# A change to a kernel

A Trainium2 kernel in Tile for eight cores. Each change is traced through the code before it is run; then its result is given, and at the end why.

## The inputs

From the reference program:

~~~python
D_MODEL = 1024
BATCH = 1
SEQ = 1024
DEPTH = 1
CHUNK = 64
HEAD_DIM = 64
RWKV_HEADS = 8
D_RWKV = RWKV_HEADS * HEAD_DIM
SB_HEADS = 8
D_SB = SB_HEADS * HEAD_DIM
DECAY_LORA = 64
AAA_LORA = 64
GATE_LORA = 128
D_FF = 4 * D_MODEL
Q_BLOCK = 128
DEEPNORM_ALPHA = (2.0 * DEPTH) ** 0.25
DEEPNORM_BETA = (8.0 * DEPTH) ** -0.25
LN_EPS = 1e-5
ADALN_EPS = 1e-6
GN_EPS = 64e-5
RW_SIZES = (D_RWKV, D_RWKV, D_RWKV, DECAY_LORA, AAA_LORA, GATE_LORA)
REST_SIZES = (D_SB, D_SB, D_SB, D_MODEL, D_MODEL)
D_SHIFT = sum(RW_SIZES)
D_IN = D_SHIFT + sum(REST_SIZES)
kernel_name = 'rwkv7_stickbreaking_hybrid_deepnorm_adaln'
~~~

The reference program's inputs, by name, type and shape, before any split over the cores:

~~~text
x: bfloat16 [1, 1024, 1024]
c: bfloat16 [1, 1024]
w_ada: bfloat16 [1, 1024, 6144]
b_ada: bfloat16 [1, 6144]
w_in: bfloat16 [1, 1024, 5376]
mu_shift: bfloat16 [1, 1792]
rw_w0: bfloat16 [1, 512]
rw_w2: bfloat16 [1, 64, 512]
rw_a0: bfloat16 [1, 512]
rw_a2: bfloat16 [1, 64, 512]
rw_g2: bfloat16 [1, 128, 512]
rw_kk: bfloat16 [1, 512]
rw_ka: bfloat16 [1, 512]
rw_rk: bfloat16 [1, 8, 64]
rw_gn_g: bfloat16 [1, 512]
rw_gn_b: bfloat16 [1, 512]
w_branch_a: bfloat16 [1, 512, 1024]
w_branch_b: bfloat16 [1, 512, 1024]
w_out: bfloat16 [1, 1024, 1024]
ln1_g: bfloat16 [1, 1024]
ln1_b: bfloat16 [1, 1024]
w_ff1: bfloat16 [1, 1024, 4096]
b_ff1: bfloat16 [1, 4096]
w_ff2: bfloat16 [1, 4096, 1024]
b_ff2: bfloat16 [1, 1024]
ln2_g: bfloat16 [1, 1024]
ln2_b: bfloat16 [1, 1024]
~~~

## The kernel

This version passes the check below.

~~~python
import math
from concourse import bass, mybir
BF = mybir.dt.bfloat16
F32 = mybir.dt.float32
ACT = mybir.ActivationFunctionType
ALU = mybir.AluOpType
ALL = ("core_a", "core_b", "hbm")
GROUPS = [list(range(8))]
ALPHA = 2.0 ** 0.25
def input_shard_spec():
    h = (None, ALL)
    return {
        "w_ada": (None, None, ALL),
        "b_ada": h,
        "rw_w0": h,
        "rw_a0": h,
        "rw_kk": h,
        "rw_ka": h,
        "rw_gn_g": h,
        "rw_gn_b": h,
        "rw_rk": (None, ALL, None),
        "rw_w2": (None, None, ALL),
        "rw_a2": (None, None, ALL),
    }
def kernel(tc, ins, outs):
    nc = tc.nc
    V, S, G, T, Q = nc.vector, nc.scalar, nc.gpsimd, nc.tensor, nc.sync
    out = outs[0]
    pid_q = Q.partition_id()
    pid_v = V.partition_id()
    pid_g = G.partition_id()
    from contextlib import ExitStack
    es = ExitStack()
    P = es.enter_context(tc.sbuf_pool(name="persist", bufs=1))
    WP = es.enter_context(tc.sbuf_pool(name="wts", bufs=14))
    PSP = es.enter_context(tc.psum_pool(name="psp", bufs=1))
    H = ExitStack()
    PH = H.enter_context(tc.sbuf_pool(name="ph", bufs=1))
    def psum(tag, n):
        def f(shape=(128, 512), dt=F32):
            return PSP.tile(list(shape), dt, name=tag, tag=tag, bufs=n)
        return f
    ps, sb_ps, po_ps, pg_ps = psum("ps", 4), psum("sb", 2), psum("po", 1), psum("pg", 1)
    def wt():
        return WP.tile([128, 2048], BF, name="w", tag="w")
    def mm(o, l, r, start=True, stop=True):
        return T.matmul(o, lhsT=l, rhs=r, start=start, stop=stop)
    def after(b, a):
        tc.add_manual_dep(b.ins, a.ins.name,
                          mybir.DependencyInfo(mybir.DependencyClass.NoSync, mybir.DependencyReason.DATA),
                          reason="act tables")
    pt_ = lambda nm, shape=(128, 128), dt=BF: P.tile(list(shape), dt, name=nm)
    A = ExitStack()
    PA = A.enter_context(tc.sbuf_pool(name="pa", bufs=1))
    xin = ins["x"][0]
    c_col = PA.tile([128, 8], BF, name="c_col")
    S.dma_start(c_col[:], ins["c"][0].rearrange("(k p) -> p k", p=128))
    b_row = PA.tile([1, 768], BF, name="b_row")
    S.dma_start(b_row[:], ins["b_ada"][:, :])
    chain_ = []
    def load(dst, src):
        i = Q.dma_start(dst, src)
        if len(chain_) >= 3:
            tc.add_manual_dep(i.ins, chain_[-3].ins.name,
                              mybir.DependencyInfo(mybir.DependencyClass.Sync, mybir.DependencyReason.DATA),
                              reason="few loads in flight")
        chain_.append(i)
    xo = pt_("xo", (128, 1024))
    wada = []
    wa_src = ins["w_ada"][0].rearrange("(kb p) n -> p kb n", p=128)
    for i in range(4):
        t = wt()
        tv = t[:, 0:1536].rearrange("p (a b) -> p a b", a=2)
        load(tv, wa_src[:, 2 * i:2 * i + 2, :])
        wada.append(tv)
        if i == 0:
            load(xo[:], xin[bass.ds(pid_q * 128, 128), :])
    xt = []
    for i in range(8):
        t = PA.tile([128, 1024], BF, name=f"x{i}")
        load(t[:], xin[i * 128:(i + 1) * 128, :])
        xt.append(t)
    W = ins["w_in"][0].rearrange("(kb p) n -> p kb n", p=128)
    wh = PH.tile([128, 8, 8, 64], BF, name="wh")
    RG, KG, VG, WG, AG_, VS, QS, KS = range(8)
    load(wh[:, :, WG:AG_ + 1, :].rearrange("p k a b -> p k (a b)"), W[:, :, 1536:1664])
    for g, off in ((KG, 512), (RG, 0), (VG, 1024), (QS, 1792), (KS, 2304), (VS, 2816)):
        load(wh[:, :, g, :], W[:, :, bass.ds(pid_q * 64 + off, 64)])
    ident, ones, negTi, negones = pt_("ident"), pt_("ones"), pt_("negTi"), pt_("negones")
    B16, mD, mT16, o32, o64, bones = pt_("B16"), pt_("mD"), pt_("mT16"), pt_("o32"), pt_("o64"), pt_("bones")
    mS, mneg, zeros, aIh, aIl = pt_("mS"), pt_("mneg"), pt_("zeros"), pt_("aIh"), pt_("aIl")
    sel = pt_("sel", (4, 2))
    m3 = pt_("m3", (128, 384))
    I2 = pt_("I2", (128, 64))
    rmask = pt_("rmask", (128, 512))
    neghalf = pt_("neghalf", (128, 8), F32)
    ebias = pt_("ebias", (128, 1), F32)
    V.memset(ebias[:], 12.0 * math.log(2.0))
    V.memset(neghalf[:], -0.5)
    V.memset(zeros[:], 0.0)
    G.memset(ones[:], 1.0)
    G.memset(ident[:], 1.0)
    G.affine_select(ident[:], ident[:], [[-1, 128]], ALU.is_equal, 0.0, base=0, channel_multiplier=1)
    V.tensor_tensor(sel[:], ident[0:4, 0:2], ident[0:4, 2:4], op=ALU.add)
    pw = pg_ps()
    wrm = PA.tile([128, 512], BF, name="wrm")
    V.memset(wrm[:], 0.0)
    for _ in range(9):
        mm(pw[:], zeros[:], wrm[:])
    prow = pt_("prow", (10, 64))
    mu3 = ins["mu_shift"][0, 0:1536].rearrange("(g h d) -> g h d", g=3, h=8)
    G.dma_start(prow[0:3, :].unsqueeze(1), mu3[:, bass.ds(pid_g, 1), :])
    G.dma_start(prow[3:5, :], ins["mu_shift"][0, 1536:1664].rearrange("(a d) -> a d", a=2))
    def rstd(var, eps, pool, name):
        ve = pool.tile([128, 1], F32, name=name + "e", tag=name + "e")
        rs = pool.tile([128, 1], F32, name=name + "r", tag=name + "r")
        V.tensor_scalar(ve[:], var, eps, None, op0=ALU.add)
        G.tensor_tensor(rs[:], ve[:], neghalf[:, 0:1], op=ALU.pow)
        return rs[:]
    def stats(src, name, eps, pool):
        st = pool.tile([128, 2, 6], F32, name=name + "s", tag=name + "s")
        mv = pool.tile([128, 2], F32, name=name + "m", tag=name + "m")
        for j in range(2):
            V.bn_stats(st[:, j, :], src(j))
        V.bn_aggr(mv[:], st[:].rearrange("p a b -> p (a b)"))
        return mv[:, 0:1], rstd(mv[:, 1:2], eps, pool, name)
    th = PA.tile([128, 8], F32, name="th")
    S.activation(th[:], c_col[:], ACT.Tanh, scale=0.5)
    sc_ = PA.tile([128, 8], F32, name="sc_")
    V.tensor_scalar(sc_[:], th[:], 0.5, 0.5, op0=ALU.mult, op1=ALU.add)
    silu = PA.tile([128, 8], BF, name="silu")
    V.tensor_tensor(silu[:], sc_[:], c_col[:], op=ALU.mult)
    st0 = PA.tile([128, 2, 6], F32, name="st0")
    mv0 = PA.tile([128, 2], F32, name="mv0")
    ve0 = PA.tile([128, 1], F32, name="ve0")
    for j in range(2):
        V.bn_stats(st0[:, j, :], xo[:, 512 * j:512 * j + 512])
    V.bn_aggr(mv0[:], st0[:].rearrange("p a b -> p (a b)"))
    V.tensor_scalar(ve0[:], mv0[:, 1:2], 1e-6, None, op0=ALU.add)
    G.tensor_tensor(mv0[:, 1:2], ve0[:], neghalf[:, 0:1], op=ALU.pow)
    hl = PA.tile([128, 4], BF, name="hl")
    V.tensor_copy(hl[:, 0:2], mv0[:])
    V.tensor_tensor(hl[:, 2:4], mv0[:], hl[:, 0:2], op=ALU.subtract)
    prw = pg_ps((4, 128))
    i_prw = mm(prw[:], hl[:], ident[:])
    srow = PA.tile([4, 128], BF, name="srow")
    i_srow = V.tensor_copy(srow[:], prw[:])
    pr0, pr1 = ps(), ps()
    for kb in range(8):
        w = wada[kb // 2][:, kb % 2, :]
        i_g = mm(pr0[0:1, :], silu[:, kb:kb + 1], w[:, 0:512], kb == 0, kb == 7)
        i_h = mm(pr1[0:1, 0:256], silu[:, kb:kb + 1], w[:, 512:768], kb == 0, kb == 7)
        if kb >= 6:
            after(i_g, i_prw)
            after(i_h, i_prw)
    arow = PA.tile([1, 768], BF, name="arow")
    after(V.tensor_tensor(arow[:, 0:512], pr0[0:1, :], b_row[:, 0:512], op=ALU.add), i_srow)
    after(V.tensor_tensor(arow[:, 512:768], pr1[0:1, 0:256], b_row[:, 512:768], op=ALU.add), i_srow)
    ada = PA.tile([1, 8, 768], BF, name="ada")
    srows = PA.tile([4, 8, 128], BF, name="srows")
    with tc.collective(replica_groups=GROUPS, shared_outs=[srows[:], ada[:]], sems=2) as cc:
        inc = cc.remote_dma_broadcast_einops(srows[:], srow[:], remote_sem=cc.sems[0], repeat="R p f -> S p R f")
        inc2 = cc.remote_dma_broadcast_einops(ada[:], arow[:], remote_sem=cc.sems[1], repeat="R p f -> S p R f")
        cc.wait_inc(cc.sems[0], inc, acquire=[srows[:]])
        cc.wait_inc(cc.sems[1], inc2, acquire=[ada[:]])
    adaf = ada[:].rearrange("p r f -> p (r f)")
    w2, a2 = pt_("w2"), pt_("a2")
    for t, nm in ((w2, "rw_w2"), (a2, "rw_a2")):
        V.memset(t[:], 0.0)
        for hf in range(2):
            S.dma_start(t[64 * hf:64 * hf + 64, 64 * hf:64 * hf + 64], ins[nm][0])
    for j, nm in enumerate(("rw_w0", "rw_a0", "rw_kk", "rw_ka", "rw_rk")):
        S.dma_start(prow[5 + j:6 + j, :], ins[nm][0] if nm == "rw_rk" else ins[nm][:, :])
    hT = PH.tile([128, 8, 1026], BF, name="hT")
    G.memset(hT[:, :, 0:2], 0.0)
    cols = pt_("cols", (128, 48), F32)
    pst = pg_ps((128, 8, 2))
    for i in range(8):
        mm(pst[:, i, :], srows[:, i, :], sel[:])
    sts = PA.tile([128, 8, 2], F32, name="sts")
    V.tensor_copy(sts[:], pst[:])
    pc = pg_ps()
    for j in range(16):
        mm(pc[:, j:j + 1], adaf[:, j * 128:(j + 1) * 128], ones[0:1, 0:1])
    V.tensor_copy(cols[:, 0:8], pc[:, 0:8])
    V.tensor_scalar(cols[:, 8:16], pc[:, 8:16], 1.0, None, op0=ALU.add)
    for hf in range(2):
        mk = (lambda q: ps((128, 2, 512), BF)) if hf == 0 else \
             (lambda q: (sb_ps, sb_ps, po_ps, pg_ps)[q]((128, 2, 512), BF))
        tb = [mk(q) for q in range(4)]
        for i4 in range(4):
            i = 4 * hf + i4
            for _ in range(3 if i < 4 else 0):
                mm(pw[:], zeros[:], xt[i][:, 0:512])
            V.tensor_scalar(xt[i][:], xt[i][:], sts[:, i, 0:1], sts[:, i, 1:2], op0=ALU.subtract, op1=ALU.mult)
            for kb in range(8):
                T.transpose(tb[kb // 2][:, kb % 2, i4 * 128:(i4 + 1) * 128], xt[i][:, kb * 128:(kb + 1) * 128],
                            ident[:])
        for kb in range(8):
            dst = hT[:, kb, 2 + 512 * hf:514 + 512 * hf]
            src = tb[kb // 2][:, kb % 2, :]
            if kb // 2 % 2:
                V.tensor_scalar(dst, src, cols[:, 8 + kb:9 + kb], cols[:, kb:kb + 1], op0=ALU.mult, op1=ALU.add)
            else:
                S.activation(dst, src, ACT.Identity, bias=cols[:, kb:kb + 1], scale=cols[:, 8 + kb:9 + kb])
    pc2 = pg_ps()
    for j in range(24, 40):
        mm(pc2[:, j:j + 1], adaf[:, j * 128:(j + 1) * 128], ones[0:1, 0:1])
    V.tensor_copy(cols[:, 24:32], pc2[:, 24:32])
    V.tensor_scalar(cols[:, 32:40], pc2[:, 32:40], 1.0, None, op0=ALU.add)
    gb = {}
    for nm, off, sc in (("g1", 2048, 0.5), ("g2", 5120, 1.0)):
        t = pt_(nm, (128, 1024))
        for n in range(2):
            p = po_ps()
            mm(p[:], ones[0:1, :], adaf[:, off + n * 512:off + (n + 1) * 512])
            S.activation(t[:, n * 512:(n + 1) * 512], p[:], ACT.Copy, scale=sc)
        gb[nm] = t
    pp = pg_ps((64, 10), BF)
    T.transpose(pp[:], prow[:], ident[0:10, 0:10])
    pcol = pt_("pcol", (128, 20), F32)
    for hf in range(2):
        V.tensor_copy(pcol[64 * hf:64 * hf + 64, 0:10], pp[:])
    MU = {RG: 0, KG: 1, VG: 2, WG: 3, AG_: 4}
    W0H, A0H, KKC, KAH, RKC, OMU, NKK, OKA = 10, 11, 7, 12, 9, 13, 18, 19
    V.tensor_scalar(pcol[:, 10:12], pcol[:, 5:7], 0.5, None, op0=ALU.mult)
    V.tensor_scalar(pcol[:, 12:13], pcol[:, 8:9], 0.5, None, op0=ALU.mult)
    V.tensor_scalar(pcol[:, 13:18], pcol[:, 0:5], -1.0, 1.0, op0=ALU.mult, op1=ALU.add)
    V.tensor_scalar(pcol[:, 18:19], pcol[:, 7:8], -1.0, None, op0=ALU.mult)
    V.tensor_scalar(pcol[:, 19:20], pcol[:, 12:13], -1.0, 1.0, op0=ALU.mult, op1=ALU.add)
    rkb = pt_("rkb", (128, 1))
    V.tensor_copy(rkb[:], pcol[:, 9:10])
    pcv = lambda j: pcol[:, j:j + 1]
    wzg = pt_("wzg", (128, 8, 128))
    Q.dma_start(wzg[:], W[:, :, 1664:1792])
    muzg = pt_("muzg", (128, 1))
    Q.dma_start(muzg[:], ins["mu_shift"][0, 1664:1792].unsqueeze(1))
    g2w = pt_("g2w", (128, 512))
    Q.dma_start(g2w[:], ins["rw_g2"][0])
    gts = []
    for kb in range(8):
        t = wt()
        Q.dma_start(t[:], W[:, kb, 3328:5376])
        gts.append(t)
    gng, gnb = pt_("gng", (128, 64)), pt_("gnb", (128, 64))
    Q.dma_start(gng[:], ins["rw_gn_g"][0:1, :].to_broadcast([128, 64]))
    Q.dma_start(gnb[:], ins["rw_gn_b"][0:1, :].to_broadcast([128, 64]))
    bff1r = pt_("bff1r", (32, 128))
    Q.dma_start(bff1r[:], ins["b_ff1"][0].rearrange("(f p) -> f p", p=128))
    wbr, wo = {}, []
    for nm in ("w_branch_b", "w_branch_a"):
        wbr[nm] = []
        for i in range(2):
            t = wt()
            tv = t[:].rearrange("p (a n) -> p a n", a=2)
            Q.dma_start(tv, ins[nm][0, 256 * i:256 * i + 256, :].rearrange("(a p) n -> p a n", a=2))
            wbr[nm] += [tv[:, 0, :], tv[:, 1, :]]
    for i in range(4):
        t = wt()
        tv = t[:].rearrange("p (a n) -> p a n", a=2)
        Q.dma_start(tv, ins["w_out"][0, 256 * i:256 * i + 256, :].rearrange("(a p) n -> p a n", a=2))
        wo.append(tv)
    V.memset(bones[:], 0.0)
    V.memset(bones[0:64, 0:64], 1.0)
    V.memset(bones[64:128, 64:128], 1.0)
    V.memset(rmask[:], 1.0)
    V.memset(rmask[:].rearrange("p (c t) -> p c t", t=64)[:, :, 0:1], 0.0)
    V.tensor_copy(I2[0:64, :], ident[0:64, 0:64])
    V.tensor_copy(I2[64:128, :], ident[64:128, 64:128])
    a_hi = 1.1875
    V.tensor_scalar(aIh[:], ident[:], a_hi, None, op0=ALU.mult)
    V.tensor_scalar(aIl[:], ident[:], ALPHA - a_hi, None, op0=ALU.mult)
    G.memset(negones[:], -1.0)
    G.affine_select(mS[:], ones[:], [[1, 128]], ALU.is_gt, 0.0, base=0, channel_multiplier=-1)
    G.affine_select(negTi[:], negones[:], [[-1, 128]], ALU.is_ge, 0.0, base=0, channel_multiplier=1)
    V.tensor_scalar(mneg[:], mS[:], 30000.0, -30000.0, op0=ALU.mult, op1=ALU.add)
    V.tensor_tensor(m3[:, 128:256], mS[:], bones[:], op=ALU.mult)
    V.tensor_tensor(m3[:, 0:128], m3[:, 128:256], ident[:], op=ALU.add)
    V.tensor_copy(m3[:, 256:384], m3[:, 0:128])
    b3 = lambda t: t[:].rearrange("p (a b) -> p a b", b=16)
    G.affine_select(b3(B16), b3(ones), [[-16, 8], [0, 16]], ALU.is_ge, 0.0, base=0, channel_multiplier=1)
    G.affine_select(b3(B16), b3(B16), [[16, 8], [0, 16]], ALU.is_ge, 0.0, base=15, channel_multiplier=-1)
    G.affine_select(mD[:], B16[:], [[-1, 128]], ALU.is_gt, 0.0, base=0, channel_multiplier=1)
    V.tensor_tensor(mT16[:], B16[:], mS[:], op=ALU.mult)
    for tl, n in ((o32, 32), (o64, 64)):
        h = n // 2
        v = tl[:].rearrange("p (a b) -> p a b", b=n)
        o = ones[:].rearrange("p (a b) -> p a b", b=n)
        G.affine_select(v, o, [[-n, 128 // n], [0, n]], ALU.is_ge, 0.0, base=0, channel_multiplier=1)
        G.affine_select(v, v, [[n, 128 // n], [0, n]], ALU.is_ge, 0.0, base=h - 1, channel_multiplier=-1)
        G.memset(v[:, :, 0:h], 0.0)
    A.close()
    B = ExitStack()
    PB = B.enter_context(tc.sbuf_pool(name="pb", bufs=1, reuse_waits="tile"))
    bt = lambda nm, shape=(128, 512), dt=BF, tag=None, bufs=None: PB.tile(list(shape), dt, name=nm, tag=tag or nm, bufs=bufs)
    tmp = lambda nm: bt(nm, tag="tmp", bufs=26)
    tf = lambda nm: bt(nm, dt=F32, tag="tf", bufs=4)
    def zfold(g):
        z = ps()
        for kb in range(8):
            for hf in range(2):
                mm(z[64 * hf:64 * hf + 64, :], wh[:, kb, g, :], hT[:, kb, 2 + 512 * hf:514 + 512 * hf],
                   kb == 0, kb == 7)
        return z
    def zmix(g, nm):
        z = zfold(g)
        zs = bt(nm + "z", (128, 514), tag="zz", bufs=2)
        S.copy(zs[:, 2:514], z[:])
        m = tmp(nm)
        S.activation(m[:], z[:], ACT.Identity, scale=pcv(OMU + MU[g]))
        V.memset(zs[0:64, 1:2], 0.0)
        V.tensor_copy(zs[64:128, 1:2], z[0:64, 511:512])
        d = tmp(nm + "d")
        V.tensor_scalar(d[:], zs[:, 1:513], pcv(MU[g]), None, op0=ALU.mult)
        V.tensor_tensor(m[:], d[:], m[:], op=ALU.add)
        return m
    cE = math.exp(-0.5)
    c8 = lambda t: t[:].rearrange("p (c t) -> p c t", c=8)
    j4 = lambda t: t[:].rearrange("p (j t) -> p j t", j=4)
    q4 = lambda ap: ap.rearrange("p j (a t) -> p j a t", a=2)
    def lora(wm, src):
        u = ps()
        mm(u[:], wm[:], src[:])
        return u
    wmix = zmix(WG, "zw")
    tw = tmp("tw")
    S.activation(tw[:], wmix[:], ACT.Tanh)
    amix = zmix(AG_, "za")
    u = lora(w2, tw)
    ld = tf("ld")
    S.activation(ld[:], u[:], ACT.Tanh, bias=pcv(W0H), scale=0.5)
    V.tensor_scalar(ld[:], ld[:], -0.5 * cE, -0.5 * cE, op0=ALU.mult, op1=ALU.add)
    cum = tf("cum")
    V.tensor_tensor_scan(cum[:], rmask[:], ld[:], 0.0, op0=ALU.mult, op1=ALU.add)
    u = lora(a2, amix)
    ta = tmp("ta")
    last_tanh = S.activation(ta[:], u[:], ACT.Tanh, bias=pcv(A0H), scale=0.5)
    kmix = zmix(KG, "k")
    ksq = tmp("ksq")
    S.activation(ksq[:], kmix[:], ACT.Square, scale=pcv(KKC))
    ss = ps()
    mm(ss[:], bones[:], ksq[:])
    ssm = tf("ssm")
    V.tensor_scalar(ssm[:], ss[:], 1e-24, None, op0=ALU.max)
    e1 = bt("e1", (128, 8, 66))
    em = tmp("em")
    V.memset(e1[:, :, 1:2], 1.0)
    S_exps = [S.activation(e1[:, :, 2:66], c8(cum), ACT.Exp), S.activation(em[:], cum[:], ACT.Exp, scale=-1.0)]
    i_ln = S.activation(ssm[:], ssm[:], ACT.Ln, scale=float(2 ** 24))
    for e_ in S_exps + [last_tanh]:
        after(i_ln, e_)
    rn = tmp("rn")
    S_exps.append(S.activation(rn[:], ssm[:], ACT.Exp, bias=ebias[:], scale=-0.5))
    e1i = e1[:, :, 2:66].rearrange("p (j a) t -> p j a t", a=2)
    e1x = e1[:, :, 1:65].rearrange("p (j a) t -> p j a t", a=2)
    kkn = tmp("kkn")
    V.tensor_scalar(kkn[:], kmix[:], pcv(NKK), None, op0=ALU.mult)
    V.tensor_tensor(kkn[:], kkn[:], rn[:], op=ALU.mult)
    ar = tmp("ar")
    V.tensor_scalar(ar[:], ta[:], -0.5, -0.5, op0=ALU.mult, op1=ALU.add)
    AR = bt("AR", (128, 4, 2, 128))
    V.tensor_tensor(q4(AR[:, :, 0, :]), q4(j4(kkn)), e1x, op=ALU.mult)
    V.tensor_tensor(ar[:], kkn[:], ar[:], op=ALU.mult)
    bti, kti = bt("bti"), bt("kti")
    V.tensor_tensor(bti[:], ar[:], em[:], op=ALU.mult)
    tk = tmp("tk")
    V.tensor_scalar(tk[:], ta[:], pcv(KAH), pcv(OKA), op0=ALU.mult, op1=ALU.add)
    kp = tmp("kp")
    V.tensor_tensor(kp[:], tk[:], kmix[:], op=ALU.mult)
    V.tensor_tensor(kti[:], kp[:], em[:], op=ALU.mult)
    rmix = zmix(RG, "r")
    V.tensor_tensor(q4(AR[:, :, 1, :]), q4(j4(rmix)), e1i, op=ALU.mult)
    vmix = zmix(VG, "v")
    qT = bt("qT", (128, 1024))
    kT = bt("kT", (128, 1024))
    G.memset(qT[64:128, :], 0.0)
    G.memset(kT[64:128, :], 0.0)
    for hf in range(2):
        z = sb_ps()
        for kb in range(8):
            mm(z[:], wh[:, kb, QS:KS + 1, :].rearrange("p a b -> p (a b)"), hT[:, kb, 2 + 512 * hf:514 + 512 * hf],
               kb == 0, kb == 7)
        S.activation(qT[0:64, 512 * hf:512 * hf + 512], z[0:64, :], ACT.Copy, scale=0.125)
        S.copy(kT[0:64, 512 * hf:512 * hf + 512], z[64:128, :])
    vsz = zfold(VS)
    vsT = tmp("vsT")
    S.copy(vsT[:], vsz[:])
    hown = pt_("hown", (128, 8, 130))
    V.tensor_copy(hown[:], hT[:, :, bass.ds(pid_v * 128, 130)])
    pbf = pg_ps((128, 32), BF)
    T.transpose(pbf[:], bff1r[:], ident[0:32, 0:32])
    bff1 = pt_("bff1", (128, 32), F32)
    V.tensor_copy(bff1[:], pbf[:])
    sgm = pt_("sgm", (128, 16, 128))
    for f4 in range(4):
        p = pg_ps((128, 4, 128))
        for q in range(4):
            f = 4 * f4 + q
            for kb in range(8):
                mm(p[:, q, :], gts[kb][:, f * 128:(f + 1) * 128], hown[:, kb, 2:130], kb == 0, kb == 7)
        S.copy(sgm[:, 4 * f4:4 * f4 + 4, :], p[:])
    pz = pg_ps()
    for kb in range(8):
        mm(pz[:, 0:129], wzg[:, kb, :], hown[:, kb, 1:130], kb == 0, kb == 7)
    zgs = bt("zgs", (128, 129), F32)
    S.copy(zgs[:], pz[:, 0:129])
    muzf = bt("muzf", (128, 1), F32)
    V.tensor_copy(muzf[:], muzg[:])
    zgd = bt("zgd", (128, 128), F32)
    G.tensor_tensor(zgd[:], zgs[:, 0:128], zgs[:, 1:129], op=ALU.subtract)
    V.scalar_tensor_tensor(zgd[:], zgd[:], muzf[:], zgs[:, 1:129], op0=ALU.mult, op1=ALU.add)
    def sgz_tail(dep):
        a_ = S.activation(zgd[:], zgd[:], ACT.Tanh, scale=0.5)
        after(a_, dep)
        sgz = bt("sgz", (128, 128))
        V.tensor_scalar(sgz[:], zgd[:], 0.5, 0.5, op0=ALU.mult, op1=ALU.add)
        gT = pt_("gT", (64, 8, 128))
        for q in range(2):
            pgt = sb_ps((128, 4, 128))
            for h in range(4):
                mm(pgt[0:64, h, :], g2w[:, (4 * q + h) * 64:(4 * q + h + 1) * 64], sgz[:])
            S.copy(gT[:, 4 * q:4 * q + 4, :], pgt[0:64, :, :])
        for h in range(2):
            sl_ = sgm[:, 8 * h:8 * h + 8, :]
            after(S.activation(sl_, sl_, ACT.Tanh, scale=0.5), dep)
        return gT
    for w in wo:
        G.tensor_tensor(w, w, gb["g1"][:].unsqueeze(1).to_broadcast([128, 2, 1024]), op=ALU.mult)
    PTb = e1[:, :, 65:66].to_broadcast([128, 8, 64])
    diagP = bt("diagP", (128, 8, 64))
    rk_ = tmp("rk_")
    V.tensor_tensor(rk_[:], rmix[:], kp[:], op=ALU.mult)
    def tmaj(src, dsts, mk=ps, eng="s"):
        tp = mk((128, 4, 2, 64), BF)
        for j in range(4):
            T.transpose(tp[:, j, :, :].rearrange("p a b -> p (a b)"), src(j), ident[:])
        for (pa_, pb_), d in dsts:
            o, i = d, tp[pa_:pb_, :, :, :].rearrange("p j h d -> p h j d")
            if eng == "v":
                V.tensor_copy(o, i)
            else:
                S.copy(o, i)
    blk = lambda t: (lambda j: t[:, j * 128:(j + 1) * 128])
    G3 = bt("G3", (128, 8, 384))
    A32 = bt("A32", (128, 8, 128))
    A64 = bt("A64", (128, 8, 128))
    bc4 = lambda m: m[:].unsqueeze(1).to_broadcast([128, 4, 128])
    m2 = lambda nm: bt(nm, (128, 4, 128), tag="tmp", bufs=26)
    hp_ = lambda hf: slice(64 * hf, 64 * hf + 64)
    Dm, DT, N1, raw = [0, 0], [0, 0], [0, 0], [0, 0]
    for hf in range(2):
        hp = hp_(hf)
        pd, pba = ps((128, 4, 128)), ps((128, 4, 128))
        for j in range(4):
            mm(pba[:, j, :], bti[hp, j * 128:(j + 1) * 128], AR[hp, j, 0, :])
        for j in range(4):
            mm(pd[:, j, :], AR[hp, j, 0, :], bti[hp, j * 128:(j + 1) * 128])
        DT[hf], Dm[hf], N1[hf], raw[hf] = m2("DT"), m2("Dm"), m2("N1"), m2("raw")
        V.tensor_tensor(DT[hf][:], pba[:], bc4(mT16), op=ALU.mult)
        V.tensor_tensor(Dm[hf][:], pd[:], bc4(mD), op=ALU.mult)
        S.copy(raw[hf][:], pba[:])
        V.tensor_tensor(N1[hf][:], DT[hf][:], bc4(ident), op=ALU.add)
    for hf in range(2):
        h4 = slice(4 * hf, 4 * hf + 4)
        G.tensor_tensor(A32[:, h4, :], raw[hf][:], bc4(o32), op=ALU.mult)
    for hf in range(2):
        h4 = slice(4 * hf, 4 * hf + 4)
        G.tensor_tensor(A64[:, h4, :], raw[hf][:], bc4(o64), op=ALU.mult)
    G.tensor_tensor(diagP[:], I2[:].unsqueeze(1).to_broadcast([128, 8, 64]), PTb, op=ALU.mult)
    bst, kst = tmp("bst"), tmp("kst")
    G.tensor_tensor(c8(bst), c8(bti), PTb, op=ALU.mult)
    G.tensor_tensor(c8(kst), c8(kti), PTb, op=ALU.mult)
    Rt = bt("Rt", (128, 2, 4, 128))
    Bp = bt("Bp", (128, 2, 4, 2, 64))
    Kp = bt("Kp", (128, 2, 4, 2, 64))
    Vr = bt("Vr", (128, 2, 4, 64))
    Vs = bt("Vs", (128, 2, 4, 64))
    for t in (Bp, Kp):
        G.memset(t[0:64, :, :, 1, :], 0.0)
        G.memset(t[64:128, :, :, 0, :], 0.0)
    R = Rt[:].rearrange("p h j d -> p (h j) d")
    Vr8 = Vr[:].rearrange("p h j d -> p (h j) d")
    Vs8 = Vs[:].rearrange("p h j d -> p (h j) d")
    def bmm(lhs, rhs, nm, add=None, dst=None):
        res = []
        for hf in range(2):
            o = dst[:, 4 * hf:4 * hf + 4, :] if dst is not None else m2(nm)[:]
            p = ps((128, 4, 128))
            pe_add = add is not None and hf == 1
            if pe_add:
                mm(p[:], ident[:], add[hf][:], True, False)
            for j in range(4):
                mm(p[:, j, :], lhs[hf][:, j, :], rhs[hf][:, j, :], not pe_add, not pe_add or j == 3)
            if hf == 1:
                S.copy(o, p[:])
            elif add is not None:
                V.tensor_tensor(o, p[:], add[hf][:], op=ALU.add)
            else:
                V.tensor_copy(o, p[:])
            res.append(o)
        return res
    sp2 = lambda t: [t[:, 0:4, :], t[:, 4:8, :]]
    D2 = bmm(DT, Dm, "D2")
    D2T = bmm(Dm, DT, "D2T")
    N2 = bmm(D2, N1, "N2", add=N1)
    D4 = bmm(D2T, D2, "D4")
    D4T = bmm(D2, D2T, "D4T")
    tmaj(blk(vmix), [((0, 128), Vr[:])])
    for tau in range(8):
        hf, j = divmod(tau, 4)
        hp = hp_(hf)
        pg = ps((128, 384))
        mm(pg[:, 0:128], bti[hp, j * 128:(j + 1) * 128], AR[hp, j, 1, :])
        mm(pg[:, 128:384], kti[hp, j * 128:(j + 1) * 128], AR[hp, j, :, :].rearrange("p a t -> p (a t)"))
        V.tensor_tensor(G3[:, tau, :], pg[:], m3[:], op=ALU.mult)
    tmaj(lambda j: AR[:, j, 0, :], [((0, 128), Rt[:, :, :, 0:64])])
    N3 = bmm(D4, N2, "N3", add=N2)
    D8 = bmm(D4T, D4, "D8")
    pv = ps((128, 8, 64))
    for tau in range(8):
        mm(pv[:, tau, :], G3[:, tau, 128:256], Vr8[:, tau, :])
    S.copy(R[:, :, 64:128], pv[:])
    Nt = bt("Nt", (128, 8, 128))
    N = bmm(D8, N3, "N4", add=N3, dst=Nt)
    A32s, A64s, Rs = sp2(A32), sp2(A64), sp2(R)
    r1 = bmm(N, Rs, "r1")
    r2 = bmm(A32s, r1, "r2", add=Rs)
    tmaj(blk(bst), [((0, 64), Bp[0:64, :, :, 0, :]), ((64, 128), Bp[64:128, :, :, 1, :])])
    tmaj(blk(kst), [((0, 64), Kp[0:64, :, :, 0, :]), ((64, 128), Kp[64:128, :, :, 1, :])])
    r3 = bmm(N, r2, "r3")
    r4 = bmm(A64s, r3, "r4", add=Rs)
    bon = bt("bon", (128, 8), F32)
    yb = bt("yb", (128, 8, 64))
    for hf in range(2):
        pbn = ps()
        for j in range(4):
            mm(pbn[:, j:j + 1], rk_[64 * hf:64 * hf + 64, j * 128:(j + 1) * 128], rkb[64 * hf:64 * hf + 64, :])
        S.copy(bon[:, 4 * hf:4 * hf + 4], pbn[:, 0:4])
    G.tensor_tensor(yb[:], Vr8, bon[:].unsqueeze(2).to_broadcast([128, 8, 64]), op=ALU.mult)
    G.tensor_tensor(yb[:], yb[:], gnb[:].unsqueeze(1).to_broadcast([128, 8, 64]), op=ALU.add)
    r5 = bmm(N, r4, "r5")
    r6 = bmm(A32s, r5, "r6", add=r4)
    WU = bt("WU", (128, 8, 128))
    bmm(N, r6, "WU", dst=WU)
    QT = bt("QT")
    PhiT = bt("PhiT", (128, 4, 2, 64))
    Phi0 = bt("Phi0", (128, 4, 64))
    Psi = bt("Psi", (128, 4, 2, 64), F32)
    Psb = bt("Psb", (128, 4, 64))
    P2T = bt("P2T", (128, 4, 64))
    Ps2 = bt("Ps2", (128, 4, 64), F32)
    X = bt("X", (128, 4, 2, 64))
    G.memset(X[0:64, 0, 0, :], 0.0)
    dP = diagP[:].rearrange("p (j a) d -> p j a d", a=2)
    for hf in range(2):
        hp = hp_(hf)
        pphi = ps((128, 4, 2, 64))
        pph0 = ps((128, 4, 64))
        ppsi = ps((128, 4, 2, 64))
        for j in range(4):
            tau = 4 * hf + j
            mm(pphi[hp, j, :, :].rearrange("p a d -> p (a d)"), WU[:, tau, 0:64],
               Bp[:, hf, j, :, :].rearrange("p a d -> p (a d)"))
            mm(pph0[hp, j, :], Bp[:, hf, j, 0, :], WU[:, tau, 0:64])
            for a in range(2):
                mm(ppsi[hp, j, a, :], Bp[:, hf, j, a, :], WU[:, tau, 64:128], True, False)
                mm(ppsi[hp, j, a, :], Kp[:, hf, j, a, :], Vr8[:, tau, :], False, True)
        V.tensor_tensor(PhiT[hp], pphi[hp], dP[hp], op=ALU.add)
        V.tensor_tensor(Phi0[hp], pph0[hp], dP[hp, :, 0, :], op=ALU.add)
        S.copy(Psb[hp], ppsi[hp, :, 0, :])
        S.copy(Psi[hp], ppsi[hp])
        p2 = ps((128, 2, 4, 64))
        for j in range(4):
            mm(p2[hp, 0, j, :], Phi0[hp, j, :], PhiT[hp, j, 1, :])
            mm(p2[hp, 1, j, :], PhiT[hp, j, 1, :], Psb[hp, j, :])
        S.copy(P2T[hp], p2[hp, 0])
        V.tensor_tensor(Ps2[hp], p2[hp, 1], Psi[hp, :, 1, :], op=ALU.add)
    for hf in range(2):
        hp = hp_(hf)
        pq = ps()
        for j in range(4):
            mm(pq[hp, j * 128:(j + 1) * 128], WU[:, 4 * hf + j, 0:64], G3[:, 4 * hf + j, 0:128])
        V.tensor_tensor(j4(QT)[hp], j4(pq)[hp], AR[hp, :, 1, :], op=ALU.add)
    send_y = bt("send_y", (64, 8, 128))
    send_o = bt("send_o", (64, 8, 128))
    recv_y = pt_("recv_y", (64, 8, 128))
    recv_o = pt_("recv_o", (64, 8, 128))
    for hf in range(2):
        hp = hp_(hf)
        py = pg_ps((128, 4, 64))
        mm(py[:], zeros[:], AR[:, 0, 0, :].unsqueeze(1).to_broadcast([128, 2, 128]), True, False)
        for j in range(4):
            tau = 4 * hf + j
            mm(py[:, j, :], G3[:, tau, 0:128], WU[:, tau, 64:128], False, False)
            mm(py[:, j, :], G3[:, tau, 256:384], Vr8[:, tau, :], False, False)
        for j in range(4):
            p = 4 * hf + j
            nh, nj = divmod(p + 1, 4)
            np_ = hp_(nh)
            if p == 0:
                V.tensor_copy(X[0:64, 1, 0, :], Ps2[0:64, 0, :])
            elif p < 7:
                px = ps((128, 64))
                mm(px[hp, :], P2T[hp, j, :], X[hp, j, 0, :])
                V.tensor_tensor(X[np_, nj, 0, :], px[hp, :], Ps2[hp, j, :], op=ALU.add)
            px = ps((128, 64))
            mm(px[hp, :], PhiT[hp, j, 0, :], X[hp, j, 0, :])
            V.tensor_tensor(X[hp, j, 1, :], px[hp, :], Psi[hp, j, 0, :], op=ALU.add)
            for a in range(2):
                mm(py[64 * a:64 * a + 64, j, :], QT[hp, j * 128 + a * 64:j * 128 + a * 64 + 64], X[hp, j, a, :],
                   False, j == 3)
        st = bt("gs", (128, 4, 6), F32, bufs=2)
        mv = bt("gm", (128, 4, 2), F32, bufs=2)
        for j in range(4):
            V.bn_stats(st[:, j, :], py[:, j, :])
        for j in range(4):
            V.bn_aggr(mv[:, j, :], st[:, j, :])
        ve = bt("ge", (128, 4), F32, bufs=2)
        rs = bt("gr", (128, 4), F32, bufs=2)
        V.tensor_scalar(ve[:], mv[:, :, 1], 64e-5, None, op0=ALU.add)
        G.tensor_tensor(rs[:], ve[:], neghalf[:, 0:4], op=ALU.pow)
        yc = bt("yc", (128, 4, 64), F32, bufs=2)
        yn = bt("yn", (128, 4, 64), bufs=2)
        for j in range(4):
            V.scalar_tensor_tensor(yc[:, j, :], py[:, j, :], mv[:, j, 0:1], gng[:], op0=ALU.subtract, op1=ALU.mult)
        pt = ps((64, 4, 128), BF)
        for j in range(4):
            V.scalar_tensor_tensor(yn[:, j, :], yc[:, j, :], rs[:, j:j + 1], yb[:, 4 * hf + j, :],
                                   op0=ALU.mult, op1=ALU.add)
            T.transpose(pt[:, j, :], yn[:, j, :], ident[:])
        V.tensor_copy(send_y[:, 4 * hf:4 * hf + 4, :], pt[:])
    tmaj(blk(vsT), [((0, 128), Vs[:])], mk=sb_ps)
    seg = {}
    for J in range(8):
        for hf in range(2):
            lo = max(J * 128, 512 * hf)
            if lo < 512 * hf + 512:
                seg[J, hf] = (lo, 512 * hf + 512)
    sp = {J: bt(f"sp{J}", (128, 1024 - 128 * J)) for J in range(8)}
    sl = lambda t, J, lo, hi: t[J][:, lo - 128 * J:hi - 128 * J]
    order = [(J, 0) for J in (3, 2, 1, 0)] + [(J, 1) for J in range(7, -1, -1)]
    for J, hf in order:
        lo, hi = seg[J, hf]
        z = sb_ps()
        mm(z[:, 0:hi - lo], kT[:, J * 128:(J + 1) * 128], qT[:, lo:hi])
        last_sp = S.activation(sl(sp, J, lo, hi), z[:, 0:hi - lo], ACT.Softplus)
        for e_ in S_exps:
            after(last_sp, e_)
        if lo == J * 128:
            d = sp[J][:, 0:128]
            V.tensor_tensor(d, d, mS[:], op=ALU.mult)
    for hf in range(2):
        po = po_ps((64, 512))
        Js = [J for J in range(8) if (J, hf) in seg]
        for J in Js:
            lo, hi = seg[J, hf]
            n = hi - lo
            e = sb_ps()
            mm(e[:, 0:n], kT[:, J * 128:(J + 1) * 128], qT[:, lo:hi], True, False)
            if lo == J * 128:
                mm(e[:, 0:128], ident[:], mneg[:], False, False)
            Ls = [L for L in range(J, 8) if (L, hf) in seg]
            for L in Ls:
                l2, h2_ = seg[L, hf]
                mm(e[:, l2 - lo:n], negTi[:] if L == J else negones[:], sl(sp, L, l2, h2_), False, L == Ls[-1])
            att = bt("att", (128, 512), tag="att", bufs=3)
            last_e = S.activation(att[:, 0:n], e[:, 0:n], ACT.Exp)
            after(last_e, last_sp)
            mm(po[:, lo - 512 * hf:512], Vs8[:, J, :], att[:, 0:n], J == 0, J == Js[-1])
        V.tensor_copy(send_o[:, 4 * hf:4 * hf + 4, :].rearrange("p a t -> p (a t)"), po[:])
    gT = sgz_tail(last_sp)
    ccx = tc.collective(replica_groups=GROUPS, shared_outs=[recv_o[:], recv_y[:]], sems=2)
    with ccx as cc:
        inc_o = cc.remote_dma_broadcast_einops(recv_o[:], send_o[:], remote_sem=cc.sems[0],
                                               rearrange="R p S f -> S p R f")
        inc_y = cc.remote_dma_broadcast_einops(recv_y[:], send_y[:], remote_sem=cc.sems[1],
                                               rearrange="R p S f -> S p R f")
        cc.wait_inc(cc.sems[0], inc_o, acquire=[recv_o[:]])
        cc.wait_inc(cc.sems[1], inc_y, acquire=[recv_y[:]])
    B.close()
    H.close()
    C = ExitStack()
    WP2 = C.enter_context(tc.sbuf_pool(name="wts2", bufs=12, reuse_waits="tile"))
    PC = C.enter_context(tc.sbuf_pool(name="pc", bufs=1, reuse_waits="tile"))
    ct = lambda nm, shape=(128, 1024), dt=BF: PC.tile(list(shape), dt, name=nm)
    wt2 = lambda: WP2.tile([128, 2048], BF, name="w2t", tag="w2t")
    wf1, wf2 = [], []
    for i in range(16):
        t = wt() if i < 6 else wt2()
        hh, kb = divmod(i, 8)
        Q.dma_start(t[:], ins["w_ff1"][0, 128 * kb:128 * kb + 128, 2048 * hh:2048 * hh + 2048])
        wf1.append(t)
    bcs = {}
    for nm in ("ln1_g", "ln1_b", "ln2_g", "ln2_b", "b_ff2"):
        t = ct("bc_" + nm)
        Q.dma_start(t[:], ins[nm][0:1, :].to_broadcast([128, 1024]))
        bcs[nm] = t
    for i in range(16):
        t = wt2() if i < 2 else wt()
        tv = t[:].rearrange("p (a n) -> p a n", a=2)
        Q.dma_start(tv, ins["w_ff2"][0, 256 * i:256 * i + 256, :].rearrange("(a p) n -> p a n", a=2))
        wf2.append(tv)
    pk_o, pk_y = ct("pk_o", (128, 4, 128)), ct("pk_y", (128, 4, 128))
    ev = lambda t, u: t[:].rearrange("p (a b) t -> p a b t", b=2)[:, :, u, :]
    for u in range(2):
        V.tensor_copy(pk_o[64 * u:64 * u + 64, :, :], ev(recv_o, u))
    for u in range(2):
        V.tensor_tensor(pk_y[64 * u:64 * u + 64, :, :], ev(recv_y, u), ev(gT, u), op=ALU.mult)
    mT = ct("mT", (128, 8, 128))
    yaT = ct("yaT", (128, 8, 128))
    def branch(w, pk, q):
        p = ps((128, 4, 128))
        for f in range(4):
            c0 = (4 * q + f) * 128
            for h in range(4):
                mm(p[:, f, :], w[h][:, c0:c0 + 128], pk[:, h, :], h == 0, h == 3)
        return p
    for q in range(2):
        sl_ = slice(4 * q, 4 * q + 4)
        p = branch(wbr["w_branch_b"], pk_o, q)
        V.scalar_tensor_tensor(mT[:, sl_, :], sgm[:, 8 + 4 * q:12 + 4 * q, :], 1.0, p[:], op0=ALU.add, op1=ALU.mult)
    for q in range(2):
        sl_ = slice(4 * q, 4 * q + 4)
        p = branch(wbr["w_branch_a"], pk_y, q)
        V.scalar_tensor_tensor(yaT[:, sl_, :], sgm[:, sl_, :], 1.0, p[:], op0=ALU.add, op1=ALU.mult)
        V.tensor_tensor(mT[:, sl_, :], mT[:, sl_, :], yaT[:, sl_, :], op=ALU.add)
    x1p = [ps(), ps()]
    for n in range(2):
        sln = slice(n * 512, (n + 1) * 512)
        mm(x1p[n][:], aIh[:], xo[:, sln], True, False)
        mm(x1p[n][:], aIl[:], xo[:, sln], False, False)
        for kb in range(8):
            mm(x1p[n][:], mT[:, kb, :], wo[kb // 2][:, kb % 2, sln], False, kb == 7)
    def lnorm(src, name, eps, g, b, dst):
        mu, rs = stats(src, name, eps, PC)
        t = PC.tile([128, 2, 512], F32, name=name + "t")
        for j in range(2):
            s_ = slice(512 * j, 512 * j + 512)
            V.scalar_tensor_tensor(t[:, j, :], src(j), mu, g[:, s_], op0=ALU.subtract, op1=ALU.mult)
        for j in range(2):
            s_ = slice(512 * j, 512 * j + 512)
            V.scalar_tensor_tensor(dst[:, s_], t[:, j, :], rs, b[:, s_], op0=ALU.mult, op1=ALU.add)
    x1 = ct("x1", dt=F32)
    lnorm(lambda j: x1p[j][:], "l1", 1e-5, bcs["ln1_g"], bcs["ln1_b"], x1)
    mu, rs = stats(lambda j: x1[:, 512 * j:512 * j + 512], "l2", 1e-6, PC)
    h2 = ct("h2")
    h2T = ct("h2T", (128, 8, 128))
    for j in range(2):
        s_ = slice(512 * j, 512 * j + 512)
        V.tensor_scalar(h2[:, s_], x1[:, s_], mu, rs, op0=ALU.subtract, op1=ALU.mult)
        p = ps((128, 4, 128), BF)
        for q in range(4):
            kb = 4 * j + q
            T.transpose(p[:, q, :], h2[:, kb * 128:(kb + 1) * 128], ident[:])
            V.tensor_scalar(h2T[:, kb, :], p[:, q, :], cols[:, 32 + kb:33 + kb], cols[:, 24 + kb:25 + kb],
                            op0=ALU.mult, op1=ALU.add)
    hid = ct("hid", (128, 32, 128))
    for f4 in range(8):
        p = ps((128, 4, 128))
        for q in range(4):
            f = 4 * f4 + q
            for kb in range(8):
                mm(p[:, q, :], wf1[8 * (f // 16) + kb][:, (f % 16) * 128:(f % 16 + 1) * 128], h2T[:, kb, :],
                   kb == 0, kb == 7)
            S.activation(hid[:, f, :], p[:, q, :], ACT.Relu, bias=bff1[:, f:f + 1])
        V.tensor_tensor(hid[:, 4 * f4:4 * f4 + 4, :], hid[:, 4 * f4:4 * f4 + 4, :], hid[:, 4 * f4:4 * f4 + 4, :],
                        op=ALU.mult)
    pf = [sb_ps(), sb_ps()]
    for n in range(2):
        for f in range(32):
            mm(pf[n][:], hid[:, f, :], wf2[f // 2][:, f % 2, n * 512:(n + 1) * 512], f == 0, f == 31)
    xb = ct("xb", dt=F32)
    G.tensor_tensor(xb[:], gb["g2"][:], bcs["b_ff2"][:], op=ALU.mult)
    V.scalar_tensor_tensor(xb[:], x1[:], ALPHA, xb[:], op0=ALU.mult, op1=ALU.add)
    x2 = ct("x2", dt=F32)
    for n in range(2):
        sln = slice(n * 512, (n + 1) * 512)
        V.tensor_tensor(x2[:, sln], pf[n][:], gb["g2"][:, sln], op=ALU.mult)
        V.tensor_tensor(x2[:, sln], x2[:, sln], xb[:, sln], op=ALU.add)
    ob = ct("ob")
    lnorm(lambda j: x2[:, 512 * j:512 * j + 512], "l3", 1e-5, bcs["ln2_g"], bcs["ln2_b"], ob)
    every = ct("every", (128, 8, 1024))
    with tc.collective(replica_groups=GROUPS, shared_outs=[every[:]], sems=1) as cc:
        inc = cc.remote_dma_broadcast_einops(every[:], ob[:], remote_sem=cc.sems[0], repeat="R p f -> S p R f")
        cc.wait_inc(cc.sems[0], inc, acquire=[every[:]])
    Q.dma_start(out[0].rearrange("(r p) d -> p r d", p=128), every[:])
    C.close()
    es.close()
~~~

## The check

Each version is built for the chip and then run in the instruction-level simulator with its race detector on. The run must end, and the outputs must be finite and agree with the reference within bounds. A version can fail by a data race, a semaphore race, a deadlock, NaN or inf, wrong values, a read of memory that it has not written, or a refusal by the build. The simulator fills memory that was never written with NaN and refuses most reads of bytes that still belong to an earlier tile. Tile gives a tile its slot at its first write; tiles of one tag take their slots in the order in which the code first writes them, while other ready work may be reordered; a deadlock over slots is found when the kernel is built.

## Change 1, to the kernel above

~~~diff
--- before.py
+++ after.py
@@ -191,7 +191,7 @@
         for i4 in range(4):
             i = 4 * hf + i4
             for _ in range(3 if i < 4 else 0):
-                mm(pw[:], zeros[:], xt[i][:, 0:512])
+                after(mm(pw[:], zeros[:], xt[i][:, 0:512]), i_h)
             V.tensor_scalar(xt[i][:], xt[i][:], sts[:, i, 0:1], sts[:, i, 1:2], op0=ALU.subtract, op1=ALU.mult)
             for kb in range(8):
                 T.transpose(tb[kb // 2][:, kb % 2, i4 * 128:(i4 + 1) * 128], xt[i][:, kb * 128:(kb + 1) * 128],
~~~

### Trace

1. The diff has one hunk, in the `for i4 in range(4)` loop. The warm-up matmul `mm(pw[:], zeros[:], xt[i][:, 0:512])` is now wrapped in `after(..., i_h)`. No tile, shape, pool tag, bank or semaphore is altered. Each wrapped matmul gains one NoSync edge from the `i_h` instruction.

2. Which instruction is `i_h`? It is rebound by `i_h = mm(pr1[0:1, 0:256], silu[:, kb:kb + 1], w[:, 512:768], kb == 0, kb == 7)` for kb = 0..7. After the loop it is the kb = 7 matmul, the last of the AdaLN row product. Later code does not rebind it before the hf loop; `inc`, `w2`, `t`, `tb`, `i` and `w` are other names. The name is therefore defined and holds an instruction object.

3. Does `mm` return something with `.ins`? `mm` returns `T.matmul(...)`, and existing lines `after(i_g, i_prw)` and `after(i_h, i_prw)` pass such results in both positions, b and a. `after(b, a)` reads `b.ins` and `a.ins.name`, so the types match.

4. Trips. For hf = 0, i = 0..3, `range(3 if i < 4 else 0)` gives three matmuls each, twelve in all. For hf = 1, i = 4..7, the range is 0 and no edge is added. First trip: from pr1's kb = 7 matmul to the warm-up on `xt[0]`. Middle: `xt[2]`. Last: the third on `xt[3]`. All have the direction earlier code to later code.

5. Could the edge close a cycle? `i_h` at kb = 7 depends on `silu`, `wada[3]`, its accumulation predecessors in `pr1`, and `i_prw`. `i_prw` needs `hl` and `ident`; `hl` comes from `xo` statistics and `neghalf`. None of these reads `xt[i]`, the warm-up result or a transpose. The loads of `xt` are after `wada` on the chained queue and the chain edges go to `chain_[-3]`, an earlier load. So no path leads from a warm-up matmul back to `i_h`.

6. Could slots close one instead? `pw = pg_ps()` has tag "pg" with bufs=1. Its first write is in the nine warm-ups on `wrm`. The next tile of that tag is `prw = pg_ps((4, 128))`, whose first write is `i_prw`. The later loop still writes `pw`. A tile is released once all its accessors are done, so if `pw` were held through the loop, `prw` could not take the slot before the twelve loop matmuls finish.

7. Following that: in the code before the change, `prw` waits for the release of `pw`, which depends on the twelve loop matmuls on `xt[0..3]`. Those read raw `xt[i]` loaded by DMA and `zeros`; they do not need `sts`, since the `V.tensor_scalar` overwriting `xt[i]` follows them in code. So they can run early, ahead of `prw`, and the printed version builds. That reading fits the code: the warm-ups fill the array while loads arrive.

8. With the change, each of the twelve matmuls must follow `i_h` at kb = 7. That instruction carries `after(i_h, i_prw)` because kb >= 6. `i_prw` is the first write of `prw` and needs the single pg slot, which `pw` holds until the twelve matmuls are done. The chain is: warm-up waits for `i_h`; `i_h` waits for `i_prw`; `i_prw` waits for `pw`'s release; the release waits for the warm-up. Step 5 missed this because it followed only data edges; with the slot edge the cycle closes.

9. Is there another way out of the cycle? Could `prw` take a different bank? `pg_ps` passes `bufs=n` with n = 1, so no. Could `pw` be released after its nine first writes? Release depends on all accessors of the tile, and the loop matmuls are accessors of the same `pw` object. Tags are also written in code order, so `prw` cannot go before `pw`. A NoSync class does not weaken this: the edge still orders scheduling, and both ends are on the tensor engine's queue. PSUM total is 4 + 2 + 1 + 1 = 8 banks, so nothing is spare either.

10. Remaining aspects. Operands are unchanged: bf16 `zeros` and `xt`, 512 fp32 columns in one bank, which the Trainium skill's PSUM page allows. Values would be unaffected, as `pw` is never read. No race arises, since the edge only adds order.

11. Weighing: the only fault is the slot cycle of step 8, independent of timing, since every member is a fixed edge or a one-buffer slot. The forecast is a deadlock found when the kernel is built, the scheduler being unable to place `prw` or the loop warm-ups.

Verdict before the run: it deadlocks (chance of passing: 4 in 100).

### Result

The version deadlocked.

~~~text
concourse.bass_interp.DeadlockException: Deadlock detected!
Tile pg_213 (needed by I-214, InstMatmult from kernel.py::47) is waiting for a slot of tag 'pg' (without tag= or offset=, a tile's tag is its name) of pool 'psp' (bufs=1); all of that tag's slots are held by pg_181.
Tile w_484 (needed by I-485, InstDMACopy from kernel.py::261) is waiting for a slot of tag 'w' (without tag= or offset=, a tile's tag is its name) of pool 'wts' (bufs=14); all of that tag's slots are held by w_127, w_452, w_454, w_456, w_458, w_460, w_462, w_464, w_466, w_474, w_476, w_478, w_480, w_482.
If the tiles on a line above must be live at the same time, raise bufs= for their tag or give some of them another tag.
Core 0, ins I-216, InstTensorCopy from kernel.py::147 deadlocked waiting for instruction I-214, InstMatmult from kernel.py::47 to complete in instruction I-216
Core 0, ins I-231, InstMatmult from kernel.py::47 deadlocked waiting for instruction I-214, InstMatmult from kernel.py::47 to start in instruction I-231
Core 0, ins I-232, InstMatmult from kernel.py::47 deadlocked waiting for instruction I-214, InstMatmult from kernel.py::47 to start in instruction I-232
Core 0, ins I-236, InstTensorTensor from kernel.py::157 deadlocked waiting for instruction I-233, InstMatmult from kernel.py::47 to complete in instruction I-236
Core 0, ins I-236, InstTensorTensor from kernel.py::157 deadlocked waiting for instruction I-216, InstTensorCopy from kernel.py::147 to start in instruction I-236
Core 0, ins I-237, InstTensorTensor from kernel.py::158 deadlocked waiting for instruction I-234, InstMatmult from concourse/kerne
~~~

## Trying a fix

Step 8 found the fault: `pg_213`, first written by I-214, is `prw`; its holder `pg_181` is `pw`. `w_484` is its consequence, with `w_127` likely the last `wada` tile. A repair can use another tile for the twelve warm-ups; tag `po` is unused until hf = 1.

~~~diff
--- before.py
+++ after.py
@@ -185,4 +185,5 @@
     V.tensor_copy(cols[:, 0:8], pc[:, 0:8])
     V.tensor_scalar(cols[:, 8:16], pc[:, 8:16], 1.0, None, op0=ALU.add)
+    pw = po_ps()
     for hf in range(2):
         mk = (lambda q: ps((128, 2, 512), BF)) if hf == 0 else \
~~~

The first `pw` now ends with its nine matmuls, so `prw` gets its slot and `i_h` can run. The new tile is first written at hf = 0, before the `po` tile of hf = 1, which waits only for the twelve warm-ups. PSUM stays at eight banks and nothing reads the warm-up results. The remaining risk is a second slot cycle hidden behind the first; none shows in the tag orders, so a pass is likely. Chance of passing: 94 in 100.

The patched version passed the check.

The pass confirms that a second tile, on tag `po`, frees `prw` while all twelve warm-ups keep their edge from `i_h`; the patched version was not run on a chip. It cures the fault and gives up no part of the change. The first `po` tile of hf = 1 now waits for the warm-ups. Taking the first `pw` from `po_ps()` would also free the `pg` slot, but was not run. The run does not identify `w_127`.

## Why change 1 failed

The deciding rule is that a tile keeps its slot until its last accessor is done, and that the next tile of a one-buffer tag waits for that release. It comes from Tile's slot handling; the message names the holder but not the rule, and agrees with it. Before the change the twelve warm-ups read only `zeros` and raw `xt`, so they could be ordered before `i_prw` and `pw` could be released.

On a chip. The build stops while the instructions are being ordered, so no program exists and nothing reaches a chip.

The trace in hindsight. The forecast was right, and by the right cause. Step 8 decided it, and step 6 supplied the slot half.

Step 5 is false in "no path leads from a warm-up matmul back to `i_h`": one leads through the release of `pw` and `i_prw`. Step 8 corrects it, though its remark that step 5 "followed only data edges" is not exact: step 5 also followed the ordering edge to `i_prw` and the load chain, and what it left out was the slot.

The recounts hold: twelve warm-ups in the loop, nine before it, 4 + 2 + 1 + 1 = 8 banks. Step 9's lack of a spare bank did not bar a remedy, since the patched version uses the `po` slot before its own first tile in the code needs it.

The result settles step 6's conditional about holding `pw`. Step 7's early ordering is inferred from the code, and the passing build of the kernel before the change agrees with it. The pass of the patched version shows no second fault behind the first.

To carry over. When an ordering edge is added to an instruction that uses a tile, follow the edge's source back to see whether it needs a later tile that must wait for that tile's slot. With one buffer this is the next tile of the tag. The slot's release is an edge of the graph too.
